# A change to a kernel

A Trainium2 kernel in Tile. Each change is traced through the code before it is run; then its result is given, and at the end why.

## The inputs

From the reference program:

~~~python
D_MODEL = 1024
BATCH = 1
SEQ = 256
DEPTH = 1
N_HEADS = 8
N_KV_HEADS = 2
HEAD_DIM = 64
WINDOW = 128
BLOCK = 128
ATTN_Q = N_HEADS * HEAD_DIM
ATTN_KV = N_KV_HEADS * HEAD_DIM
N_BUCKETS = 32
MAX_EXACT = N_BUCKETS // 2
MAX_DISTANCE = 128
GM_WIDTH = 512
GM_GROUPS = 4
GM_GROUP_DIM = GM_WIDTH // GM_GROUPS
GM_CHUNK = 128
IN_WIDTH = ATTN_Q + 2 * ATTN_KV + 2 * GM_WIDTH + 2 * D_MODEL
N_GROUPS = 4
EXPERTS_PER_GROUP = 8
N_EXPERTS = N_GROUPS * EXPERTS_PER_GROUP
TOP_K = 2
D_EXPERT = 512
MOE_BLOCK = 128
EPS = 1e-6
NEG = -1e30
DEPTH_2 = 2
CHUNK = 64
CONV_CH = 512
CONV_WIDTH = 3
GLA_HEADS = 4
GLA_DK = 64
GLA_DV = 128
GLA_KW = GLA_HEADS * GLA_DK
GLA_VW = GLA_HEADS * GLA_DV
GATE_RANK = 16
GATE_NORMALIZER = 16.0
GATE_LOG_MIN = -1.0
MIX_WIDTH = CONV_CH + GLA_VW
IN_WIDTH_2 = 3 * CONV_CH + 2 * GLA_KW + 2 * GLA_VW + GATE_RANK
D_FF = 2816
N_EXPERTS_2 = 8
D_FF_EXPERT = 2816
N_DENSE = (DEPTH_2 + 1) // 2
N_MOE = DEPTH_2 // 2
LN_EPS = 1e-5
RMS_EPS = 1e-6
def setup_inputs(seed=0):
    out = dict(first_inputs(seed))
    for name, value in second_inputs(seed + 1).items():
        if name != "x":
            out[name + "_2"] = value
    return out
def setup_inputs(seed=0):
    import zlib
    import numpy as np
    out = dict(_drawn_inputs(seed))
    spreads = {}
    factors = {'sinks': 4.456,
     'gm_ln_g': 3.038,
     'gm_ln_b': 2.764,
     'b_router_g': 8.0,
     'b_router_e': 3.885,
     'gk_b_2': 7.548,
     'gla_norm_w_2': 5.591}
    for name, (base, spread) in spreads.items():
        noise = np.random.default_rng([zlib.crc32(name.encode()), seed]).standard_normal(out[name].shape)
        drawn = base * np.exp(spread * noise) if base else spread * noise
        out[name] = jnp.asarray(drawn.astype(out[name].dtype))
    for name, factor in factors.items():
        out[name] = (out[name] * factor).astype(out[name].dtype)
    return out
~~~

## The kernel

This version passes the check below. Parts that the changes do not touch are left out, as marked.

~~~python
from contextlib import ExitStack
import numpy as np
import concourse.bass as bass
import concourse.tile as tile
from concourse import mybir
F32 = mybir.dt.float32
F32R = mybir.dt.float32r
BF16 = mybir.dt.bfloat16
I32 = mybir.dt.int32
U32 = mybir.dt.uint32
PSUM = bass.MemoryType.PSUM
DRAM = bass.MemoryType.DRAM
# ... lines 13 to 17 left out
D = 1024
# ... lines 19 to 44 left out
def laid_out(I):
# ... lines 46 to 51 left out
    def rows(a):
# ... lines 53 to 63 left out
    put("sink", rows(I["sinks"][0]))
    put("br1", np.concatenate([rows(I["b_router_g"][0]), rows(I["b_router_e"][0])], axis=1))
# ... lines 66 to 82 left out
    gm[:, 0] = rows(I["gm_ln_g"][0])
    gm[:, 1] = rows(I["gm_ln_b"][0])
    gm[:, 2] = I["gm_w_s"][0].transpose(1, 0, 2).reshape(P, 512)
    gm[:, 3] = rows(I["gm_b_s"][0])
    pos = np.zeros((P, SEQ + 64), np.int32)
    pos[:, :SEQ] = I["positions"][0]
    for g in range(4):
        pos[32 * g:32 * g + 32, SEQ:] = I["positions"][0].reshape(2, 4, 4, 8)[:, :, g].reshape(1, 64)
    return {"table": t, "gm": gm, "pos": pos}
class Build:
    def __init__(self, tc, es, ins, out, dbg=None):
        self.tc, self.nc, self.I, self.out, self.dbg = tc, tc.nc, ins, out, dbg
        self.es = es
        self.const = es.enter_context(tc.tile_pool(name="const", bufs=1))
        self.ringp = es.enter_context(tc.tile_pool(name="ring", bufs=RING))
        self.splitp = es.enter_context(tc.tile_pool(name="split", bufs=AHEAD + 1))
        self.psum = es.enter_context(tc.tile_pool(name="psum", bufs=4, space=PSUM))
        self.dram = es.enter_context(tc.tile_pool(name="scratch", bufs=1, space=DRAM))
        self.small = es.enter_context(tc.tile_pool(name="small", bufs=2))
        self.accp = es.enter_context(tc.tile_pool(name="accp", bufs=1))
        self.phase = None
        self.jobs = []
        self.tiles = {}
        self.order = []
        self.last = {}
        self.live = {}
        self.sent = 0
        self.freed = 0
        self.done_set = set()
        self.later = []
        self.slow = []
# ... lines 114 to 119 stand in the diff
        if key is not None:
            if key not in self.last:
                self.order.append(key)
            self.last[key] = len(self.jobs)
        self.jobs.append((run, key, "slow" if slow else split))
    def send(self, most=RING):
        while self.sent < len(self.order) and self.sent < self.freed + most:
            key = self.order[self.sent]
            t = self.ringp.tile([P, 4096], F32, name="w", tag="w")
            for view, src in self.tiles[key]:
                self.nc.sync.dma_start(view(t), src)
            self.live[key] = t
            self.sent += 1
    def there(self, key):
        while key not in self.live:
            self.slow.pop(0)()
        return self.live[key]
    def used(self, key):
        self.done_set.add(key)
        while self.freed < len(self.order) and self.order[self.freed] in self.done_set:
            self.live.pop(self.order[self.freed])
            self.freed += 1
        self.send()
    def ahead(self, i=None):
        nc = self.nc
        n = next(k for k, j in enumerate(self.todo) if j >= (self.at if i is None else i))
        while self.nxt < len(self.todo) and self.nxt <= n + AHEAD:
            k = self.todo[self.nxt]
            if any(self.at < wall < k for wall in self.walls):
                break
            _, key, part = self.jobs[k]
# ... lines 151 to 162 left out
                    t = t.rearrange("p (a b c) -> p a b c", a=dims[0], b=dims[1])
                return t
            nc.scalar.activation(shaped(hi), src, AF.Copy)
            nc.vector.tensor_sub(shaped(lo), src, shaped(hi).bitcast(F32))
            flat = lambda t: t[:, :size].rearrange("p (a b) -> p a b", a=dims[0])
            self.parts[k] = (flat(hi), flat(lo))
            self.nxt += 1
            if self.last[key] == k:
                self.used(key)
    def run(self):
        self.todo = [i for i, j in enumerate(self.jobs) if callable(j[2])]
        self.parts, self.nxt = {}, 0
        for self.at, (run, key, split) in enumerate(self.jobs):
            if split == "slow":
                run(self.there(key), lambda key=key: self.used(key))
            elif split is not None:
                self.ahead(self.at)
                run(*self.parts.pop(self.at))
                self.catch_up()
            elif key is not None:
                run(self.there(key))
                if self.last[key] == self.at:
                    self.used(key)
                self.catch_up()
            else:
                run()
    def catch_up(self, all=False):
        for tasks, n in ((self.chain, 0 if all else 2), (self.slow, len(self.slow) if all else 3)):
            for _ in range(min(n, len(tasks))):
                tasks.pop(0)()
        while all and self.later or self.later and self.later[0][0] <= 0:
# ... lines 194 to 199 stand in the diff
    def ps(self, tag="mm", name=None):
        return self.psum.tile([P, 512], F32, name=name or tag, tag=tag)
    def new_phase(self, name):
        if self.phase is not None:
            self.phase.close()
        self.phase = ExitStack()
        self.pp = self.phase.enter_context(self.tc.tile_pool(name=name, bufs=1))
    def t(self, shape, name, dt=F32, bufs=None, tag=None):
        kw = {} if bufs is None else {"bufs": bufs}
        return self.pp.tile(shape, dt, name=name, tag=tag or name, **kw)
    def sm(self, shape, name, dt=F32):
        return self.small.tile(shape, dt, name=name, tag=name)
    def dump(self, name, ap):
        if self.dbg is not None:
            self.dbg(self, name, ap)
    def transpose(self, out, in_):
        n = in_.shape[0]
        b = in_.base_partition() if callable(in_.base_partition) else in_.base_partition
        self.nc.tensor.transpose(out, in_, self.ident[b:b + n, b:b + n])
    def mm(self, out, lhsT, rhs, start, stop):
        self.nc.tensor.matmul(out, lhsT=lhsT, rhs=rhs, start=start, stop=stop)
    def mm3(self, todo, ready):
        order = ((0, 0), (0, 1), (1, 0)) if ready else ((0, 0), (1, 0), (0, 1))
        for k, (a, b) in enumerate(order):
            for out, lhsT, rhs, start, stop in todo:
                self.mm(out, lhsT[a], rhs[b], start and k == 0, stop and k == 2)
    def split(self, hi, lo, x):
        nc = self.nc
        nc.scalar.activation(hi, x, AF.Copy)
        nc.vector.tensor_sub(lo, x, hi.bitcast(F32))
    def stats(self, x):
# ... lines 231 to 235 left out
    def scaled(self, out, x, st, eps, rms):
# ... lines 237 to 240 left out
        if rms:
            nc.vector.scalar_tensor_tensor(out=r, in0=mv[:, 0:1], scalar=mv[:, 0:1], in1=mv[:, 1:2],
                                           op0=OP.mult, op1=OP.add)
# ... lines 244 to 256 left out
    def add_normed(self, acc, grow, xn, eps, rms):
        nc = self.nc
        self.finish()
        self.spare = "acc"
        sl = [slice(h * 512, (h + 1) * 512) for h in range(2)]
        y = [self.sm([P, 512], "sv") for _ in range(2)]
        for h in range(2):
            nc.vector.tensor_mul(y[h], acc[2 + h], grow[:, sl[h]])
            nc.gpsimd.tensor_add(self.x[1][:, sl[h]], self.x[1][:, sl[h]], y[h])
        for h in range(2):
            nc.vector.tensor_mul(acc[h], acc[h], grow[:, sl[h]])
        for h in range(2):
            nc.vector.tensor_add(self.x[0][:, sl[h]], self.x[0][:, sl[h]], acc[h])
        for t in range(2):
            if rms:
                q = self.sm([P, 1], "ms")
                nc.scalar.activation(xn[t], self.x[t], AF.Square, accum_out=q)
                nc.vector.tensor_scalar(out=q, in0=q, scalar1=1.0 / D, scalar2=eps, op0=OP.mult, op1=OP.add)
# ... lines 275 to 279 left out
    def turn(self, t):
        if t == 0:
            self.turned = [self.ps() for _ in range(KD // 2)]
# ... lines 283 to 285 left out
    def transposed(self, hi, lo, A, B, tmp=None):
        nc = self.nc
        todo = []
        for g in range(KD // 2):
# ... lines 290 to 292 left out
            for a in range(2):
                j = jj + a
                src, dst = ps[:, a * 256:(a + 1) * 256], d[:, a, :]
                if g % 2 == 0:
                    nc.vector.tensor_scalar(out=dst, in0=src, scalar1=A[:, j:j + 1], scalar2=B[:, j:j + 1],
                                            op0=OP.mult, op1=OP.add)
                else:
                    nc.scalar.activation(dst, src, AF.Identity, scale=A[:, j:j + 1], bias=B[:, j:j + 1])
            if hi is not None:
                todo.append(lambda jj=jj, d=d: self.split(hi[:, jj:jj + 2, :], lo[:, jj:jj + 2, :], d))
# ... lines 303 to 306 left out
        self.spare = "mm"
# ... lines 308 to 311 left out
    def setup(self):
        nc, I = self.nc, self.I
# ... lines 314 to 316 left out
        nc.sync.dma_start(self.pos, I["pos"])
        nc.sync.dma_start(self.cst, I["table"])
        for t in range(2):
            nc.sync.dma_start(self.x[t], I["x"][0, t * P:(t + 1) * P, :])
        self.send()
        self.ident = self.tab("ident")
        self.iota = self.tab("iota")
        self.bias_a = self.const.tile([P, 2, 4, P], F32, name="bias_a")
        nc.gpsimd.memset(self.bias_a, 0.0)
        self.mod = [self.const.tile([P, 48], F32, name=f"mod{i}") for i in range(3)]
        self.grow = [self.const.tile([P, D], F32, name=f"grow{i}") for i in range(2)]
        self.cs = self.const.tile([P, 16], F32, name="cs")
        self.gkw = self.const.tile([16, 2, 256], F32, name="gkw")
        self.ones = self.const.tile([P, P], F32, name="ones")
        nc.gpsimd.memset(self.ones, 1.0)
        self.upper = self.const.tile([P, P], BF16, name="upper")
        self.onesb = self.const.tile([P, P], BF16, name="onesb")
        nc.gpsimd.memset(self.onesb, 1.0)
        nc.scalar.activation(self.cs, self.tab("c"), AF.Silu)
        nc.vector.tensor_sub(self.upper, self.tab("tril"), self.ident)
    def ada_bias(self, i):
        ap = self.I["b_ada"][0:1, :] if i == 0 else self.I["ada_b_2"][i - 1:i, :]
        for k in range(2):
            o = (4 + 6 * k) * 512
            self.nc.gpsimd.dma_start(self.bias_a[0:P:32, i % 2, 2 * k:2 * k + 2, :],
                                     ap[:, o:o + 1024].rearrange("o (c g n) -> (o g) c n", g=4, n=P))
    def ada_jobs(self, i, chunks, vector=False):
        nc = self.nc
        w = self.I["w_ada"][0] if i == 0 else self.I["ada_w_2"][i - 1]
        for c in chunks:
            key = ("ada", i, c)
# ... lines 348 to 353 stand in the diff
                o = 0 if i == 0 else 8
                if vector:
                    def mul(j):
                        nc.scalar.activation(w3[:, j, :], w3[:, j, :], AF.Copy, scale=self.cs[:, o + j:o + j + 1])
                    def add(n):
                        nc.gpsimd.tensor_add(w3[:, 0:n, :], w3[:, 0:n, :], w3[:, n:2 * n, :])
                    def last():
                        acc = self.accp.tile([P, 512], F32, name="ada_acc", tag="ada_acc")
                        nc.gpsimd.tensor_add(acc, w3[:, 0, :], w3[:, 1, :])
                        done()
                        self.later.append([4, lambda: sums(c, acc)])
                    self.slow += [lambda j=j: mul(j) for j in range(KD)] + [lambda: add(4), lambda: add(2), last]
                else:
                    ps = self.ps(self.spare)
                    for j in range(KD):
                        for g in range(4):
                            self.mm(ps[32 * g:32 * g + 32, 0:P], self.cs[:, o + j:o + j + 1].to_broadcast([P, 32]), w3[:, j, g * P:(g + 1) * P],
                                    j == 0, j == KD - 1)
                    rows(c, ps)
            def sums(c, acc):
                ps = self.ps(self.spare)
                for g in range(4):
# ... lines 376 to 381 stand in the diff
                                                   in1=self.bias_a[:, i % 2, c // 6 * 2 + c % 2, :],
                                                   op0=OP.add, op1=OP.add)
                    if i > 0:
                        nc.vector.tensor_scalar_mul(s, s, 1.0 / ALPHA)
                    dst = self.grow[0 if c < 10 else 1]
                    for g in range(4):
                        o = (c % 2) * 512 + g * P
# ... lines 389 to 396 stand in the diff
                nc.vector.scalar_tensor_tensor(out=self.mod[i][:, k], in0=ps[:, 0:P:32],
                                               scalar=1.0 if c in (2, 3, 8, 9) else 0.0,
                                               in1=self.tab(f"ada_b{i}")[:, k], op0=OP.add, op1=OP.add)
            self.job(run, key, slow=vector)
    def scale_shift(self, i, which, g, b=None):
# ... lines 402 to 408 stand in the diff
            return A, sh
        B = self.sm([P, 8], "ss_b")
        nc.vector.tensor_mul(B, sc, b)
        nc.vector.tensor_add(B, B, sh)
        return A, B
    def rel_bias_begin(self):
        nc = self.nc
        self.npk = self.t([P, SEQ], "npk", I32, tag="vT")
        self.rel_r = self.t([P, 8, 384], "rel_r", tag="s")
        self.rel_n = [self.t([P, 2, 2, 512], f"rel_n{i}", I32, tag=("sga", "sgb")[i]) for i in range(2)]
        self.rel_l = [self.t([P, 2, 2, 512], f"rel_l{i}", tag=("hh", "hl")[i]) for i in range(2)]
        nc.vector.tensor_scalar(out=self.npk, in0=self.pos[:, 0:SEQ], scalar1=-1, scalar2=None, op0=OP.bitwise_xor)
    def rel_bias_step(self, k):
        nc = self.nc
        th = self.tab("t")
        blk, nq, ns, q0 = (1, 2, 256, 2 * k) if k < 4 else (0, 4, 128, 4 * (k - 4))
        for half in range(2):
            n, lt = self.rel_n[k % 2][:, half], self.rel_l[k % 2][:, half]
            q = self.pos[:, SEQ:].rearrange("p (b i q) -> p b i q", b=2, i=4)[:, blk, 2 * half:2 * half + 2, q0:q0 + nq]
            nc.gpsimd.tensor_tensor(out=n.rearrange("p i (q s) -> p i q s", q=nq),
                                    in0=q.unsqueeze(3).to_broadcast([P, 2, nq, ns]),
                                    in1=self.npk[:, 0:ns].unsqueeze(1).unsqueeze(1).to_broadcast([P, 2, nq, ns]),
                                    op=OP.add)
            nc.scalar.activation(lt, n, AF.Sign, bias=th[:, 0:1])
            nc.vector.scalar_tensor_tensor(out=lt, in0=n, scalar=th[:, 1:2], in1=lt, op0=OP.is_lt, op1=OP.is_equal)
    def rel_bias_rows(self, k):
        blk, nq, ns, q0 = (1, 2, 256, 2 * k) if k < 4 else (0, 4, 128, 4 * (k - 4))
        ps = self.ps()
        for c in range(4):
            self.mm(ps[32 * c:32 * c + 32, :], self.tab("rb"), self.rel_l[k % 2][:, c // 2, c % 2, :], True, True)
        dst = self.rel_r[:, q0:q0 + nq, 0:256] if blk else self.rel_r[:, q0:q0 + nq, 256:384]
# ... lines 440 to 456 left out
    def first_block(self):
        nc, I, J = self.nc, self.I, self.job
# ... lines 459 to 510 left out
        step, rows = self.rel_bias_step, self.rel_bias_rows
# ... lines 512 to 516 left out
        J(lambda: rows(0))
        self.ada_jobs(0, [0])
        J(lambda: step(2))
        J(lambda: rows(1))
        self.ada_jobs(0, [1])
        J(lambda: step(3))
        J(lambda: rows(2))
        self.ada_jobs(0, [2])
        J(lambda: step(4))
        J(lambda: rows(3))
        J(lambda: step(5))
        J(lambda: rows(4))
        J(lambda: rows(5))
        self.ada_jobs(0, [3])
# ... lines 531 to 556 left out
        def scores1(a):
# ... lines 558 to 567 left out
            for kv in range(2):
                s = self.s1[:, kv * 4 + 2 * a:kv * 4 + 2 * a + 2, :]
                nc.vector.scalar_tensor_tensor(out=s, in0=ps[kv].rearrange("p (a b) -> p a b", a=2), scalar=0.125,
                                               in1=s, op0=OP.mult, op1=OP.add)
# ... lines 572 to 576 left out
        def scores0(kv):
# ... lines 578 to 584 left out
            nc.vector.scalar_tensor_tensor(out=s, in0=ps.rearrange("p (a b) -> p a b", a=4), scalar=0.125,
                                           in1=s, op0=OP.mult, op1=OP.add)
# ... lines 587 to 673 left out
        self.ada_jobs(0, [4], True)
# ... lines 675 to 679 left out
        self.ada_jobs(0, [5])
        wjob(3, 2, sig(sga, 0))
        wjob(3, 3, sig(sga, 1))
        self.ada_jobs(0, [6], True)
        for m in range(4):
            wjob(4, m, sig(sga, 2 + m))
        self.ada_jobs(0, [7])
# ... lines 687 to 690 left out
        self.ada_jobs(0, [8], True)
        for m in range(4):
            wjob(6, m, sig(sgb, 2 + m))
        self.ada_jobs(0, [9])
        self.ada_jobs(0, [10])
        for m in range(2):
            wjob(7, m, sig(sgb, 6 + m))
        self.ada_jobs(0, [11])
# ... lines 699 to 706 left out
        def merge_job(key, q):
            def split(t):
                return t.rearrange("p (i n) -> p i n", i=4)[:, :, q * 256:(q + 1) * 256]
            def run(wh, wl):
# ... lines 711 to 719 left out
                else:
                    nc.vector.tensor_mul(self.sgb[:, sl, :], self.sgb[:, sl, :], ps)
                    nc.gpsimd.tensor_add(self.sga[:, sl, :], self.sga[:, sl, :], self.sgb[:, sl, :])
                    self.later.append([1, lambda: self.split(self.mh[:, sl, :], self.ml[:, sl, :], self.sga[:, sl, :])])
            J(run, key, split)
        for q in range(4):
            merge_job("pa", q)
            if q % 2 == 0:
                self.ada_jobs(1, [q // 2])
# ... lines 729 to 733 left out
        for q in range(4):
            merge_job("pb", q)
            if q == 0:
                self.ada_jobs(1, [2])
        def out_jobs(key, w, lhs, kt, order):
            for n, c in enumerate(order):
# ... lines 740 to 742 left out
                for i in range(4):
                    def split(t, i=i):
                        return t.rearrange("p (i n) -> p i n", i=4)[:, i:i + 1, :]
                    def run(wh, wl, kk=c * 4 + i, first=n == i == 0, last=n * 4 + i == kt - 1):
                        if first:
                            self.acc = [self.ps("acc") for _ in range(4)]
# ... lines 749 to 774 left out
    def dispatch(self, v, f, n, scale):
# ... lines 776 to 789 left out
        nc.vector.tensor_scalar(out=rk, in0=Mb, scalar1=-1e6, scalar2=1e6, op0=OP.mult, op1=OP.add)
        nc.vector.tensor_tensor(out=rk, in0=rk, in1=ps[:, 0:2 * n].rearrange("p (t n) -> p t n", t=2), op=OP.add)
# ... lines 792 to 825 left out
    def ov_gather(self, rk, w, base, Pt, hi, lo, X, PT, ws):
        nc = self.nc
        for t in range(2):
            nc.vector.tensor_scalar(out=Pt[t], in0=self.iota, scalar1=float(base), scalar2=rk[:, t:t + 1], op0=OP.add,
# ... lines 830 to 837 left out
        for j in range(KD):
# ... lines 839 to 843 left out
            nc.vector.tensor_scalar(out=X[:, j, :], in0=ps[:, 0:P], scalar1=self.mA[:, j:j + 1],
                                    scalar2=self.mB[:, j:j + 1], op0=OP.mult, op1=OP.add)
# ... lines 846 to 853 left out
    def first_moe(self):
        nc, I, J = self.nc, self.I, self.job
        box = {}
        def rows():
# ... lines 858 to 861 left out
        def route():
# ... lines 863 to 875 left out
            nc.vector.tensor_tensor(out=lp[:, :, 0:4], in0=ps[:, :, 0:4], in1=bias[:, :, 0:4], op=OP.add)
            nc.vector.tensor_tensor(out=le, in0=ps[:, :, 4:36], in1=bias[:, :, 4:36], op=OP.add)
# ... lines 878 to 883 left out
            def scale():
# ... lines 885 to 888 left out
                nc.vector.tensor_reduce(out=pg, in_=z.unsqueeze(2), axis=AX.X, op=OP.add)
# ... lines 890 to 904 left out
        self.slots = slots
# ... lines 906 to 909 left out
        def gather(b):
            Pm = box["Pm"]
            XT = self.t([P, KD, 4, C1], "mxt", bufs=2)
            for jj in range(0, KD, 2):
# ... lines 914 to 920 left out
                for a in range(2):
                    j = jj + a
                    nc.vector.tensor_scalar(out=XT[:, j].rearrange("p e s -> p (e s)"), in0=ps[:, a * 256:(a + 1) * 256],
                                            scalar1=self.mA[:, j:j + 1], scalar2=self.mB[:, j:j + 1],
                                            op0=OP.mult, op1=OP.add)
# ... lines 926 to 935 left out
        def many():
            def body(e, rk, w):
                for base in (C1, C1 + P):
# ... lines 939 to 942 left out
                    self.ov_gather(rk, w, base, Pt, self.mxh, self.mxl, X, PT, ws)
                    gu = []
                    for nm in ("w_gate", "w_up"):
                        ps = self.ps()
                        for half in range(2):
                            wt = self.t([P, 4, FE1], "ov_wt", tag="mxt", bufs=2)
                            nc.sync.dma_start(wt, I[nm][0, bass.ds(e, 1), half * 512:(half + 1) * 512, :].rearrange(
                                "o (j p) n -> p (o j) n", p=P))
                            for jj in range(4):
                                j = half * 4 + jj
                                self.mm(ps, X[:, j, :], wt[:, jj, :], j == 0, j == KD - 1)
                        gu.append(ps)
                    s = self.t([P, 512], "ov_s", tag="mYh", bufs=2)
                    HT = self.t([P, 512], "ov_ht", tag="mYl", bufs=2)
                    self.ov_hidden(gu[0], gu[1], 512, s, HT)
                    Y = self.t([P, D], "ov_y")
                    for h in range(2):
                        sl = slice(h * 512, (h + 1) * 512)
                        wt = self.t([P, 4, 512], "ov_wt", tag="mxt", bufs=2)
                        nc.sync.dma_start(wt, I["w_down"][0, bass.ds(e, 1), :, sl].rearrange(
                            "o (i p) n -> p (o i) n", p=P))
                        ps = self.ps()
                        for i in range(4):
                            self.mm(ps, HT[:, i * P:(i + 1) * P], wt[:, i, :], i == 0, i == 3)
                        nc.vector.tensor_scalar_mul(Y[:, sl], ps, ws)
                    for t in range(2):
                        for h in range(2):
                            sl = slice(h * 512, (h + 1) * 512)
                            ps = self.ps()
                            self.mm(ps, PT[:, t * P:(t + 1) * P], Y[:, sl], True, True)
                            y = self.t([P, 512], "ov_s", tag="mYh", bufs=2)
# ... lines 974 to 980 stand in the diff
        J(lambda: setattr(self, "pend", {}))
        J(lambda: gather(0))
        J(lambda: self.weights())
        J(lambda: setattr(self, "acc", [self.ps("acc") for _ in range(4)]))
        for e in range(NE1):
            for nm, w in (("g", "w_gate"), ("u", "w_up")):
                self.weight((nm, e), [(lambda t: t.rearrange("p (j n) -> p j n", j=KD),
                                       I[w][0, e].rearrange("(j p) n -> p j n", p=P))])
            self.weight(("d", e), [(lambda t: t.rearrange("p (i n) -> p i n", i=4),
                                    I["w_down"][0, e].rearrange("(i p) n -> p i n", p=P))])
            box = {}
            def proj(t, e=e, a=0, box=box):
                if a == 0:
                    box["gu"] = self.ps()
                ps = box["gu"]
                XT = self.batch[e // 4][1]
                w3 = t.rearrange("p (j n) -> p j n", j=KD)
                for j in range(KD):
                    for fh in range(2):
                        self.mm(ps[64 * fh:64 * fh + 64, a * 256:(a + 1) * 256], XT[:, j, e % 4, :],
                                w3[:, j, fh * 256:(fh + 1) * 256], j == 0, j == KD - 1)
                if a == 0:
                    box["s"] = self.t([P, 256], "msg", bufs=2)
                    nc.scalar.activation(box["s"], ps[:, 0:256], AF.Silu)
                else:
                    H = self.t([P, 256], "mH", bufs=2)
                    nc.vector.tensor_mul(H, box["s"], ps[:, 256:512])
                    box["H"] = H
            def middle(e=e, box=box):
                Pm = self.batch[e // 4][0]
                ps = self.ps()
# ... lines 1012 to 1018 left out
                nc.scalar.activation(PT, ps[:, 0:256], AF.Copy)
                ws = self.sm([P, 1], "mws")
                nc.vector.tensor_copy(ws, ps[:, 256 + e:257 + e])
                box["PT"], box["ws"] = PT, ws
                if e > 0:
                    combine(e - 1)
                ps = self.ps()
                for k in range(2):
                    self.transpose(ps[:, k * P:(k + 1) * P], box["H"][:, k * P:(k + 1) * P])
                HT = self.t([P, 2, 2, C1], "mHT", bufs=2)
                nc.vector.tensor_copy(HT.rearrange("p a b c -> p (a b c)"), ps[:, 0:256])
                box["HT"] = HT
            def down(t, e=e, box=box):
                w3 = t.rearrange("p (i n) -> p i n", i=4)
                ps = self.ps()
                for i in range(4):
                    for dh in range(2):
                        self.mm(ps[64 * dh:64 * dh + 64, :], box["HT"][:, i % 2, i // 2, :],
                                w3[:, i, dh * 512:(dh + 1) * 512], i == 0, i == 3)
                Yh = self.t([P, 512], "mYh", F32R, bufs=2)
                Yl = self.t([P, 512], "mYl", F32R, bufs=2)
                nc.scalar.activation(Yh, ps, AF.Copy, scale=box["ws"])
                nc.vector.scalar_tensor_tensor(out=Yl, in0=ps, scalar=box["ws"], in1=Yh.bitcast(F32),
                                               op0=OP.mult, op1=OP.subtract)
                self.pend[e] = (box["PT"], Yh, Yl)
            J(proj, ("g", e))
            J(lambda t, f=proj: f(t, a=1), ("u", e))
            J(middle)
            if e % 4 == 2 and e < NE1 - 4:
                J(lambda b=e // 4 + 1: places(b))
                J(lambda b=e // 4 + 1: gather(b))
            J(down, ("d", e))
# ... lines 1051 to 1056 stand in the diff
        self.walls.append(len(self.jobs))
        self.job(begin)
        self.ada_jobs(i, chunks)
        for t in range(2):
            self.job(lambda t=t: self.turn(t))
    def modulated(self, l, which, g, b, hi, lo, tmp=None):
        A, B = self.scale_shift(l + 1, which, self.tab(g[0]), None if b is None else self.tab(b[0]))
        if hi is not None:
            self.ahead()
        self.transposed(hi, lo, A, B, tmp)
        self.gain(self.xn, g[1], None if b is None else b[1])
        return A, B
    def gain(self, xn, g, b):
        nc = self.nc
        rg = self.t([P, D], "row_g")
        self.bcast_row(rg, g)
        if b is not None:
            rb = self.t([P, D], "row_b")
            self.bcast_row(rb, b)
        for t in range(2):
            nc.gpsimd.tensor_mul(self.x[t], xn[t], rg)
            if b is not None:
                nc.gpsimd.tensor_add(self.x[t], self.x[t], rb)
    def mixer(self, l):
        nc, I, J = self.nc, self.I, self.job
        w = I["w_in_2"][l]
        def begin():
            self.uh = self.t([P, KD, SEQ], "uh", F32R)
            self.ul = self.t([P, KD, SEQ], "ul", F32R)
            self.smask = self.t([P, 2 * SEQ], "smask", tag="ko")
            nc.gpsimd.memset(self.smask, 1.0)
            nc.gpsimd.memset(self.smask[:, 0:2 * SEQ:64], 0.0)
            if l == 0:
                g, b = ("final_g", I["final_g"].unsqueeze(0)), None
            else:
# ... lines 1092 to 1098 stand in the diff
        for c in range(6):
            self.weight(("win2", l, c), [(lambda t: t.rearrange("p (j n) -> p j n", j=KD),
                                          w[:, c * 512:(c + 1) * 512].rearrange("(j p) n -> p j n", p=P))])
        def wjob(c, m, n, evac):
            def split(t):
                if c == 6:
                    return t[:, 0:KD * 16].rearrange("p (j n) -> p j n", j=KD)
                return t.rearrange("p (j n) -> p j n", j=KD)[:, :, m * P:(m + 1) * P]
            def run(wh, wl):
                ps = self.ps()
                o = ps[0:n, 0:SEQ]
                self.mm3([(o, (wh[:, j, :], wl[:, j, :]), (self.uh[:, j, :], self.ul[:, j, :]), j == 0, j == KD - 1)
                          for j in range(KD)], 1)
                evac(o)
            J(run, ("win2", l, c), split)
        def vjobs():
            box = {}
            for q in range(4):
                def split(t, q=q):
                    return t.rearrange("p (j n) -> p j n", j=KD)[:, 2 * q:2 * q + 2, :]
                def run(wh, wl, q=q):
                    if q == 0:
                        box["ps"] = [self.ps(), self.ps()]
                    self.mm3([(box["ps"][t], [u[:, 2 * q + jj, t * P:(t + 1) * P] for u in (self.uh, self.ul)],
                               (wh[:, jj, :], wl[:, jj, :]), q == jj == 0, 2 * q + jj == KD - 1)
                              for jj in range(2) for t in range(2)], 0)
                    if q == 3:
                        self.v2 = self.t([P, 2, 512], "v2", tag="xn0")
                        for t in range(2):
                            nc.scalar.activation(self.v2[:, t, :], box["ps"][t], AF.Copy)
                J(run, ("win2", l, 4), split)
# ... lines 1130 to 1133 left out
        def gate():
# ... lines 1135 to 1149 left out
            def summed():
                flat = lambda x: x.rearrange("p c s -> p (c s)")
                nc.vector.tensor_tensor_scan(flat(t0), self.smask, flat(t1), 0.0, OP.mult, OP.add)
# ... lines 1153 to 1172 left out
        def recurrence():
# ... lines 1174 to 1194 left out
            def state(n):
# ... lines 1196 to 1200 left out
                for c in range(2):
# ... lines 1202 to 1204 left out
                    else:
                        nc.vector.scalar_tensor_tensor(out=self.st[n + 1][:, c, :], in0=self.st[n][:, c, :],
                                                       scalar=self.dec[:, c * 4 + n:c * 4 + n + 1], in1=kv,
                                                       op0=OP.mult, op1=OP.add)
# ... lines 1209 to 1226 left out
            def norms():
# ... lines 1228 to 1231 left out
                nc.vector.tensor_scalar(out=n, in0=ps[:, 0:8], scalar1=1.0 / P, scalar2=RMS_EPS, op0=OP.mult, op1=OP.add)
# ... lines 1233 to 1256 left out
        def conv(m):
            def f(o):
                z, y = self.z[:, m, :], self.y[:, m, :]
                nc.vector.tensor_mul(z, z, o)
                w = self.tab(f"conv{l}")
                nc.vector.tensor_scalar_mul(y, z, w[:, 8 + m:9 + m])
                for k in (1, 2):
                    c = (2 - k) * 4 + m
                    nc.vector.scalar_tensor_tensor(out=y[:, k:], in0=z[:, :SEQ - k], scalar=w[:, c:c + 1], in1=y[:, k:],
                                                   op0=OP.mult, op1=OP.add)
            return f
        def conv_out(m):
            def f(o):
                nc.vector.tensor_mul(self.y[:, m, :], self.y[:, m, :], o)
                self.chain.append(lambda: self.split(self.yc[0][:, m, :], self.yc[1][:, m, :], self.y[:, m, :]))
            return f
        def ev(name, m, f=AF.Copy):
            return lambda o: nc.scalar.activation(getattr(self, name)[:, m, :], o, f)
        def alloc():
            self.q2 = self.t([P, 2, SEQ], "q2")
            self.k2 = self.t([P, 2, SEQ], "k2")
            self.z = self.t([P, 4, SEQ], "z", tag="row_g")
            self.y = self.t([P, KD, SEQ], "y")
            self.sT = self.t([P, 2, 512], "sT", tag="row_b")
            nc.gpsimd.memset(self.sT, 0.0)
        def alloc_sg():
            self.sg = self.t([P, 4, SEQ], "sg", tag="xn1")
        def steps(f):
            def g():
                self.chain += f()
            J(g)
        wjob(6, 0, 16, glow)
        J(alloc)
        for m in range(2):
            wjob(3, m, P, ev("q2", m))
# ... lines 1292 to 1297 stand in the diff
        for m in range(4):
            wjob(1, m, P, ev("z", m))
        for m in range(4):
            wjob(2, m, P, conv(m))
        if l == 0:
            self.ada_jobs(1, [9], True)
        J(alloc_sg)
        for m in range(4):
            wjob(5, m, P, ev("sg", m, AF.Silu))
        steps(gated)
        for m in range(4):
            wjob(0, m, P, conv_out(m))
        self.out_jobs(("wout", l), I["w_out_2"][l], lambda k: [y[:, k % 4, :] for y in (self.yg if k > 3 else self.yc)],
                      8, (1, 0))
    def ffn(self):
        nc, I, J = self.nc, self.I, self.job
        wg, wu, wd = I["ffn_w_gate_2"][0], I["ffn_w_up_2"][0], I["ffn_w_down_2"][0]
        def begin():
            self.uh = self.t([P, KD, SEQ], "uh", F32R)
            self.ul = self.t([P, KD, SEQ], "ul", F32R)
            tmp = [self.t([P, 4, SEQ], "u_tmp", tag="fHl", bufs=2) for _ in range(2)]
            self.modulated(0, 2, ("ln1_g0", I["ln1_g_2"][0:1, :]), ("ln1_b0", I["ln1_b_2"][0:1, :]),
                           self.uh, self.ul, lambda g: tmp[g // 2][:, g % 2 * 2:g % 2 * 2 + 2, :])
        self.enter("ffn", 0, False, None, 1, [10, 11])
        J(begin)
        NF = FF2 // P
        for c in range(6):
            n = min(512, FF2 - c * 512)
            nm = n // P
            for key, w in (("fg", wg), ("fu", wu)):
                self.weight((key, c), [(lambda t, n=n: t[:, :KD * n].rearrange("p (j n) -> p j n", j=KD),
                                        w[:, c * 512:c * 512 + n].rearrange("(j p) n -> p j n", p=P))])
# ... lines 1330 to 1352 left out
            self.ada_jobs(2, ([0, 1], [2], [3], [4], [5], [])[c], True)
            for m in range(nm):
                def split(t, m=m, nm=nm):
                    return t[:, :nm * D].rearrange("p (i n) -> p i n", i=nm)[:, m:m + 1, :]
                def run(wh, wl, m=m, c=c, box=box):
                    k = c * 4 + m
                    if k == 0:
                        self.acc = [self.ps("acc") for _ in range(4)]
# ... lines 1361 to 1365 left out
    def second_moe(self):
        nc, I, J = self.nc, self.I, self.job
        wg, wu, wd = I["moe_w_gate_2"][0], I["moe_w_up_2"][0], I["moe_w_down_2"][0]
        NC = 6
        def rows():
# ... lines 1371 to 1392 left out
        def gather(b):
            def step(g):
# ... lines 1395 to 1402 left out
                for a in range(2):
                    j = 2 * g + a
                    dst, src = self.X32[:, j, :], ps[:, a * 256:(a + 1) * 256]
                    if a == 0 and b == 0:
                        nc.vector.tensor_scalar(out=dst, in0=src, scalar1=self.mA[:, j:j + 1],
                                                scalar2=self.mB[:, j:j + 1], op0=OP.mult, op1=OP.add)
# ... lines 1409 to 1430 left out
        def proj_jobs(e, c, box):
            n = min(512, FF2 - c * 512)
            nj = 1024 // n
            for a, key in enumerate(("g2", "u2")):
                for q in range(KD // nj):
                    def split(t, n=n, q=q, nj=nj):
                        return t[:, :KD * n].rearrange("p (j n) -> p j n", j=KD)[:, q * nj:(q + 1) * nj, :]
                    def run(wh, wl, a=a, q=q, nj=nj, n=n):
                        _, Xh, Xl = self.batch[e // 2]
# ... lines 1440 to 1494 left out
        def finish(e, eb):
            def run():
                Yh = self.t([P, D], "nYh", F32R, tag="row_g")
                Yl = self.t([P, D], "nYl", F32R, tag="row_b")
                for h in range(2):
                    sl = slice(h * 512, (h + 1) * 512)
                    y = self.sm([P, 512], "sv")
                    nc.vector.scalar_tensor_tensor(out=y, in0=eb["Y"][h], scalar=eb["ws"], in1=self.grow[1][:, sl],
# ... lines 1503 to 1518 left out
        def many():
            def body(e, rk, w):
# ... lines 1521 to 1526 left out
                for c in range(NC):
                    n = min(512, FF2 - c * 512)
                    gu = []
                    for src in (wg, wu):
                        ps = self.ps()
                        for half in range(2):
                            wt = self.t([P, 4, 512], "ov_wt", tag=("nxth", "nxtl")[half])
                            nc.sync.dma_start(wt[:, :, 0:n], src[bass.ds(e, 1), half * 512:(half + 1) * 512,
                                                                 c * 512:c * 512 + n].rearrange(
                                                                     "o (j p) n -> p (o j) n", p=P))
                            for jj in range(4):
                                j = half * 4 + jj
                                self.mm(ps[:, 0:n], X[:, j, :], wt[:, jj, 0:n], j == 0, j == KD - 1)
                        gu.append(ps)
                    s = self.t([P, 512], "ov_s", tag="ns")
                    HT = self.t([P, 512], "ov_ht", tag="nTh")
                    self.ov_hidden(gu[0], gu[1], n, s, HT)
                    for h in range(2):
                        wt = self.t([P, 4, 512], "ov_wt", tag=("nxth", "nxtl")[h])
                        nc.sync.dma_start(wt[:, 0:n // P, :], wd[bass.ds(e, 1), c * 512:c * 512 + n,
                                                                 h * 512:(h + 1) * 512].rearrange(
                                                                     "o (i p) n -> p (o i) n", p=P))
                        for i in range(n // P):
                            k = c * 4 + i
                            self.mm(acc[h], HT[:, i * P:(i + 1) * P], wt[:, i, :], k == 0, k == FF2 // P - 1)
                Y = self.t([P, D], "ov_y", tag="row_b")
                for h in range(2):
                    sl = slice(h * 512, (h + 1) * 512)
                    nc.vector.scalar_tensor_tensor(out=Y[:, sl], in0=acc[h], scalar=ws, in1=self.grow[1][:, sl],
                                                   op0=OP.mult, op1=OP.mult)
                for t in range(2):
                    for h in range(2):
                        sl = slice(h * 512, (h + 1) * 512)
                        ps = self.ps()
                        self.mm(ps, PT[:, t * P:(t + 1) * P], Y[:, sl], True, True)
                        nc.vector.tensor_add(self.x[t][:, sl], self.x[t][:, sl], ps)
            self.overflow(NE2, C2, body)
# ... lines 1564 to 1569 stand in the diff
        prev = None
        waiting = None
        for e in range(NE2):
            eb = {}
            for c in range(NC):
                n = min(512, FF2 - c * 512)
                nm = n // P
                for key, w in (("g2", wg), ("u2", wu)):
                    self.weight((key, e, c), [(lambda t, n=n: t[:, :KD * n].rearrange("p (j n) -> p j n", j=KD),
                                               w[e][:, c * 512:c * 512 + n].rearrange("(j p) n -> p j n", p=P))])
                self.weight(("d2", e, c), [(lambda t, nm=nm: t[:, :nm * D].rearrange("p (i n) -> p i n", i=nm),
                                            wd[e][c * 512:c * 512 + n, :].rearrange("(i p) n -> p i n", p=P))])
            for c in range(NC):
                box = {}
                proj_jobs(e, c, box)
                more = e % 2 == 1 and e < NE2 - 1
                if more and c == NC - 1:
                    J(lambda b=e // 2 + 1: next_parts(b))
                if prev is not None:
                    down_jobs(*prev)
                    if prev[0] != e:
                        finish(prev[0], prev[3])
                        waiting = (prev[0], prev[3])
                turn(e, c, box)
                if c == 0:
                    weights_of_slots(e, eb)
                if c == 1 and waiting is not None:
                    combine(*waiting)
                    waiting = None
                if more and c == NC - 3:
                    J(lambda b=e // 2 + 1: self.chain.extend([lambda: places(b)] + gather(b)))
                prev = (e, c, box, eb)
# ... lines 1602 to 1646 left out
~~~

## The check

Each version is built for the chip and then run in the instruction-level simulator with its race detector on. The run must end, and the outputs must be finite and agree with the reference within bounds. A version can fail by a data race, a semaphore race, a deadlock, NaN or inf, wrong values, a read of memory that it has not written, or a refusal by the build. The simulator fills memory that was never written with NaN and refuses most reads of bytes that still belong to an earlier tile. Tile gives a tile its slot at its first write; tiles of one tag take their slots in the order in which the code first writes them, while other ready work may be reordered; a deadlock over slots is found when the kernel is built.

## Change 1, to the kernel above

~~~diff
--- before.py
+++ after.py
@@ -114,6 +114,7 @@
         self.chain = []
         self.spare = "mm"
         self.walls = []
+        self.pending = set()
     def weight(self, key, parts):
         self.tiles[key] = parts
     def job(self, run, key=None, split=None, slow=False):
@@ -194,6 +195,9 @@
             self.later.pop(0)[1]()
         for x in self.later:
             x[0] -= 1
+    def settled(self, need):
+        if any(need(i, c) for i, c in self.pending):
+            self.catch_up(True)
     def finish(self):
         while self.chain:
             self.chain.pop(0)()
@@ -348,6 +352,7 @@
             self.weight(key, [(lambda t: t.rearrange("p (j n) -> p j n", j=KD),
                                w[:, c * 512:(c + 1) * 512].rearrange("(j p) n -> p j n", p=P))])
             def run(t, done=None, c=c):
+                self.pending.add((i, c))
                 if c == 0 and i > 0:
                     self.ada_bias(i)
                 w3 = t.rearrange("p (j n) -> p j n", j=KD)
@@ -376,6 +381,8 @@
                     self.mm(ps[32 * g:32 * g + 32, 0:P], self.ones[:, 0:32], acc[:, g * P:(g + 1) * P], True, True)
                 rows(c, ps)
             def rows(c, ps):
+                if c in (4, 5, 10, 11):
+                    self.pending.discard((i, c))
                 s = self.sm([P, P], "ada_s")
                 if c in (4, 5, 10, 11):
                     nc.vector.scalar_tensor_tensor(out=s, in0=ps[:, 0:P], scalar=1.0 if i > 0 else 0.0,
@@ -389,8 +396,9 @@
                         nc.gpsimd.partition_broadcast(dst[:, o:o + P], s[32 * g:32 * g + 1, :])
                 else:
                     nc.vector.tensor_copy(s, ps[:, 0:P])
-                    self.later.append([1, lambda: cols(c, s)])
+                    self.later.append([1 if self.spare == "mm" else 4, lambda: cols(c, s)])
             def cols(c, s):
+                self.pending.discard((i, c))
                 ps = self.ps(self.spare)
                 self.transpose(ps[:, 0:P], s)
                 k = slice(c * 4, c * 4 + 4)
@@ -402,7 +410,7 @@
         nc = self.nc
         o = 0 if which == 1 else 24
         sh, sc = self.mod[i][:, o:o + 8], self.mod[i][:, o + 8:o + 16]
-        self.catch_up(True)
+        self.settled(lambda k, c: k == i and c // 6 == which - 1 and c % 6 < 4)
         A = self.sm([P, 8], "ss_a")
         nc.vector.tensor_mul(A, sc, g)
         if b is None:
@@ -974,7 +982,7 @@
                             nc.vector.tensor_mul(y, ps, self.grow[1][:, sl])
                             nc.vector.tensor_add(self.x[t][:, sl], self.x[t][:, sl], y)
             self.overflow(NE1, C1, body)
-        self.enter("moe1", 0, True, rows, 1, [3, 4, 5])
+        self.enter("moe1", 0, True, rows, 1, [3, 4])
         J(route)
         J(lambda: places(0))
         J(many)
@@ -1051,6 +1059,7 @@
         J(lambda: combine(NE1 - 1))
     def enter(self, name, grow, rms, xn, i, chunks):
         def begin():
+            self.settled(lambda _, c: c // 2 == (2 + 3 * grow))
             self.new_phase(name)
             self.xn = xn() if xn else [self.t([P, D], f"xn{t}") for t in range(2)]
             self.add_normed(self.acc, self.grow[grow], self.xn, RMS_EPS if rms else LN_EPS / ALPHA ** 2, rms)
@@ -1092,7 +1101,7 @@
                 g, b = ("ln2_g0", I["ln2_g_2"][0:1, :]), ("ln2_b0", I["ln2_b_2"][0:1, :])
             tmp = self.t([P, KD, SEQ], "u_tmp", tag="y")
             self.modulated(l, 1, g, b, self.uh, self.ul, lambda g: tmp[:, 2 * g:2 * g + 2, :])
-        self.enter(f"mix{l}", 1, l == 0, None, l + 1, ([6, 7], [6, 7, 8])[l])
+        self.enter(f"mix{l}", 1, l == 0, None, l + 1, [6, 7])
         J(begin)
         self.weight(("win2", l, 6), [(lambda t: t[:, 0:KD * 16].rearrange("p (j n) -> p j n", j=KD),
                                       w[:, 3072:3088].rearrange("(j p) n -> p j n", p=P))])
@@ -1292,6 +1301,7 @@
         for m in range(2):
             wjob(3, 2 + m, P, ev("k2", m))
         steps(decayed)
+        self.ada_jobs(l + 1, ([5], [8])[l], True)
         vjobs()
         steps(recurrence)
         self.ada_jobs(l + 1, ([8], [9])[l], True)
@@ -1564,6 +1574,7 @@
         self.enter("moe2", 0, False, rows, 2, [10, 11])
         J(begin)
         J(lambda: places(0))
+        J(lambda: self.settled(lambda _, c: c > 9))
         J(many)
         J(first)
         J(lambda: self.chain.append(self.weights))
~~~

### Trace

1. The hunks, in order.
 - `__init__` adds a Python set `pending`.
 - `settled(need)` calls `catch_up(True)` only if a pending `(i, c)` matches.
 - `run` adds `(i, c)`.
 - `rows` discards it for c in 4, 5, 10, 11; `cols` discards it for the rest.
 - The delay of `cols` becomes 4 while `spare` is "acc" (tag `ada_s`, two slots; PSUM tags `mm` and `acc`, four each).
 - `scale_shift` drains selectively (`mod[i]`).
 - moe1 enters with chunks [3, 4].
 - `enter` settles chunks 4, 5 or 10, 11 (`grow`).
 - Both mixers enter with [6, 7]; `ada_jobs` adds chunk 5 (l=0) or 8 (l=1) as slow work after `steps(decayed)` (`ring`, `ada_acc`).
 - moe2 settles c > 9 before `many`.

2. Is each chunk still produced exactly once? For i=1: 0, 1, 2 in the first block; 3, 4 at moe1; 6, 7, 5, 8, 9 in mixer 0; 10, 11 at ffn. That is twelve. For i=2: 0 to 5 in ffn; 6, 7, 8, 9 in mixer 1; 10, 11 at moe2. Also twelve, with no key repeated.

3. Does the set follow the work? `run` executes `self.pending.add((i, c))` before it queues slow tasks. A slow chunk goes through mul x8, add(4), add(2), `last`, then `[4, sums]`, `rows`, and for column chunks `cols`. Chunk 5 leaves the set inside `rows`, in the same Python call that issues its broadcasts to `grow[0]`. Chunk 8 leaves in `cols`, beside the write of `self.mod[i][:, k]`. No return lies between the discard and the write, and no reader's code runs there. `any(...)` has finished iterating before the drain mutates the set.

4. Does `scale_shift` ask for the right chunks? which=1 reads `mod[i][:, 0:16]`; chunk c fills columns 4c to 4c+3, so chunks 0 to 3. The predicate gives c // 6 == 0 and c % 6 < 4: the same. which=2 starts at o = 24 and reads 24 to 39, chunks 6 to 9: c // 6 == 1, c % 6 < 4. It matches. The call in mixer l passes l + 1, so i=1 then i=2; ffn passes i=1, which=2.

5. Does `enter` ask for the right rows? `dst = self.grow[0 if c < 10 else 1]`. grow=0 gives c // 2 == 2, chunks 4 and 5. grow=1 gives 5, chunks 10 and 11. `settled` stands before `add_normed`, which reads `grow`. For ffn this now matters, since (1, 5) is slow work of mixer 0: if it is still queued, the whole list is drained first. `acc` is live at that point, but `spare` is "mm" after `transposed`, so `sums` does not ask for a fifth `acc` bank.

6. Could a moved chunk overwrite a gain row too early? (1, 4) and (1, 5) write `grow[0]`; block 0's last shown use is moe1's `add_normed`, and both jobs follow it. (2, 4) and (2, 5) follow ffn's `add_normed`. (1, 10) and (1, 11) write `grow[1]` after mixer 0's `add_normed`, past moe1's overflow. (2, 10) and (2, 11) come after mixer 1's.

7. The bias table has two halves, `i % 2`. i=2 reuses half 0 when its chunk 0 runs in ffn, after all i=0 chunks. (1, 5) reads half 1, which nothing overwrites after i=1 began. That closes on the indices.

8. moe1's `many` reads `grow[1]`. Were (0, 10) and (0, 11) formerly flushed by the full drain? Both are queued without `vector`, so `rows(c, ps)` runs inside the job itself. moe2's (2, 10) and (2, 11) are likewise direct, so the new `settled` there normally finds nothing.

9. The longer delay: take mixer 0. Job (1, 6) appends `[4, cols]`; its own catch-up lowers it to 3, job (1, 7)'s to 2, and `turn` jobs call no catch-up. `scale_shift(1, 1)` may find nothing pending, so cols(6) runs after `transposed` and takes an `mm` bank. Before `transposed`, `turned` holds KD // 2 = 4 `mm` banks, all of them; but any drain in that interval evaluates `self.spare` as "acc" at the call. No request for a fifth `mm` bank appears.

10. `ada_s` has two slots. Mixer 0 holds s6 and s7 together: full, not over. A third is needed by the slow chunk 5, queued many catch-ups later, when both are gone. In mixer 1, could a leftover sums(2, 5) come due with s6 and s7 held? Its s would wait for cols(6), which needs a transpose into another bank. The transpose needs neither that third s nor anything computed from it, so ready work can pass. A drain in the `acc` interval needs three of four banks: no cycle.

11. moe1: cols(1, 3) used to run in chunk 4's catch-up; now s3 may stay alive over `many`. The printed body asks for no `ada_s` tile, so the slot is not contested. Its reader comes with the first `down` catch-up, or at the latest in mixer 0's `settled` for (1, 3), before the read of `mod[1]`.

12. `ada_acc` has one slot. In mixer 0, chunk 5 queues 11 tasks; the four v jobs pop up to 12, so `last` lands at about the fourth. Chunk 8 then needs four more catch-ups to reach its own `last`, while sums(5) is due four after the first. If the new accumulator's write comes first in code, it waits for matmuls on the old one, which are independent of it. ffn's pair [0, 1] already lands there: task 11 in catch-up 4, task 22 in catch-up 8 just ahead of sums(0). PE can go on to those matmuls while GpSimd waits, so this is a wait and not a cycle.

13. Ring: the slow job holds its tile until `done()`. `there` pops slow work while a key is absent, and the front unfreed key is then a slow one with tasks queued. RING and the middle of `ahead` are left out, so its exact reach is not decided here.

14. Does anything else lose its flush? `add_normed` still calls `finish`, which empties `chain`, and slow tasks touch only ring tiles and `const`, `accp` tiles, which survive a phase. The `later` list is gated by its head, so a delay of 4 can hold back short entries behind it. The printed short entry, the merge split, belongs to the first block, where `spare` is "mm" and the delay stays 1. Any other users of `later` or `chain` between `add_normed` and `scale_shift` would stand in left-out lines.

15. New instructions: none of a new kind. The slow path for chunks 5 and 8 uses ScalarE on SBUF, GpSimd adds on SBUF, ones-matmuls into PSUM quadrants at 0, 32, 64, 96, and VectorE reads with one PSUM input. GpSimd touches no PSUM, as the Trainium skill's PSUM page requires.

16. Weighing: no certain fault was found. The riskiest new access is the read of `grow[0]` in ffn's `add_normed` after chunk 5 became slow work, closed by `self.settled(lambda _, c: c // 2 == (2 + 3 * grow))`. The residual risk is a slot cycle from the longer-lived `ada_s`, or a hidden reliance on the full drain. The forecast is a pass.

Verdict before the run: it passes the check (chance of passing: 80 in 100).

### Result

The version passed the check.

## Why change 1 passed

A near version deadlocked:

~~~text
DeadlockException: Deadlock detected!
Tile ada_s_9328 (needed by I-9329, InstTensorCopy from kernel.py::398) is waiting for a slot of tag 'ada_s' (without tag= or offset=, a tile's tag is its name) of pool 'small' (bufs=2); all of that tag's slots are held by ada_s_9254, ada_s_9291.
Tile w_9367 (needed by I-9368, InstDMACopy from kernel.py::131) is waiting for a slot of tag 'w' (without tag= or offset=, a tile's tag is its name) of pool 'ring' (bufs=5); all of that tag's slots are held by w_9048, w_9114, w_9256, w_9293, w_9330.
If the tiles on a line above must be live at the same time, raise bufs= for their tag or give some of them another tag.
[cut]
~~~

From that version to this one:

~~~diff
--- before.py
+++ after.py
@@ -1102,5 +1102,5 @@
             tmp = self.t([P, KD, SEQ], "u_tmp", tag="y")
             self.modulated(l, 1, g, b, self.uh, self.ul, lambda g: tmp[:, 2 * g:2 * g + 2, :])
-        self.enter(f"mix{l}", 1, l == 0, None, l + 1, ([6, 7], [6, 7, 8])[l])
+        self.enter(f"mix{l}", 1, l == 0, None, l + 1, [6, 7])
         J(begin)
         self.weight(("win2", l, 6), [(lambda t: t[:, 0:KD * 16].rearrange("p (j n) -> p j n", j=KD),
@@ -1302,6 +1302,5 @@
             wjob(3, 2 + m, P, ev("k2", m))
         steps(decayed)
-        if l == 0:
-            self.ada_jobs(1, [5], True)
+        self.ada_jobs(l + 1, ([5], [8])[l], True)
         vjobs()
         steps(recurrence)
~~~

The easiest break is a third `ada_s` tile while two await `cols`. `sm` draws from pool "small" with `bufs=2`, and this change sets the delay by `[1 if self.spare == "mm" else 4, lambda: cols(c, s)]`. Inside `enter`, `add_normed` has set `self.spare = "acc"`, so the delay is 4.

With the near version's `[6, 7, 8]` in mixer 1, the jobs' catch-ups leave the entry of chunk 6 at 3, then 2. Chunk 8's `nc.vector.tensor_copy(s, ps[:, 0:P])` is therefore coded before `cols` of chunk 6, the reader that frees the first slot. The message shows this: `ada_s_9328`, needed by I-9329, an InstTensorCopy, waits while `ada_s_9254` and `ada_s_9291` hold both slots. The full `ring` (`w_9367`) is likely a consequence or a further link; the cut message prints no whole cycle.

Here `[6, 7]` makes two tiles, and `self.ada_jobs(l + 1, ([5], [8])[l], True)` moves chunk 8 to the slow path, whose `ada_s` comes after both `cols` calls. In the kernel before the change, delay 1 protected the three chunks: `cols` of 6 ran in chunk 7's catch-up. The slot count and delays come from the code; the wait comes from the message.

On a chip. No chip run of this version is shown, and a pass in the simulator leaves that open.

The trace in hindsight. The forecast was right. Step 10 decided the slot question: it counts s6 and s7 as "full, not over" and finds both gone before the added chunk needs one, which recounts correctly (`cols` of 6 and 7 run during the four `wjob(3, ...)` jobs). False step: 10, on a third `ada_s` in mixer 1 with s6 and s7 held, says "ready work can pass" and ends "no cycle"; the near run deadlocks in what is likely that state, a third tile with both slots held. The pass settles the doubts of step 12 on `ada_acc` and step 13 on the ring for this build. Steps 13 and 14 rested on left-out lines.

To carry over. When a change lengthens a deferred reader's delay, count the tiles of its tag first written before that reader is coded, for each list of chunks, against `bufs`. Do not rely on later ready work to free a slot where that work may itself depend on the write that waits.
